# A change to a kernel

A Trainium2 kernel in Tile for eight cores. Each change is traced through the code before it is run; then its result is given, and at the end why.

## The inputs

From the reference program:

~~~python
D_MODEL = 1024
BATCH = 1
SEQ = 1024
DEPTH = 2
CTX_LEN = 256
GRID_W = 64
ROPE_THETA = 10000.0
NORM_EPS = 1e-6
RET_HEADS = 4
RET_DK = 32
RET_DV = 64
RET_CHUNK = 128
RET_WIDTH = RET_HEADS * RET_DV
MLA_HEADS = 8
MLA_Q_RANK = 384
MLA_KV_RANK = 256
MLA_NOPE = 64
MLA_ROPE = 32
MLA_DV = 64
MLA_SCALE = (MLA_NOPE + MLA_ROPE) ** -0.5
ATTN_BLOCK = 128
MLA_WIDTH = MLA_HEADS * MLA_DV
POOL_WINDOWS = (2, 4, 8, 16)
POOL_GROUP = 64
POOL_WIDTH = 4 * POOL_GROUP
MIX_WIDTH = RET_WIDTH + MLA_WIDTH + POOL_WIDTH
IN_SECTIONS = (RET_HEADS * RET_DK, RET_HEADS * RET_DK, RET_WIDTH, RET_WIDTH,
               MLA_Q_RANK, MLA_KV_RANK, MLA_ROPE, POOL_WIDTH)
IN_WIDTH = 2 * RET_HEADS * RET_DK + 2 * RET_WIDTH + MLA_Q_RANK + MLA_KV_RANK + MLA_ROPE + POOL_WIDTH
D_FF = 2816
CONV_WIDTH = 3
kernel_name = 'hybrid_ret_mla_pool_prefix_dit'
~~~

The reference program's inputs, by name, type and shape, before any split over the cores:

~~~text
x: bfloat16 [1, 1024, 1024]
c: bfloat16 [1, 1024]
ctx: bfloat16 [1, 256, 1024]
c_ctx: bfloat16 [1024]
w_mod: bfloat16 [2, 1024, 6144]
b_mod: bfloat16 [2, 6144]
norm1_g: bfloat16 [2, 1024]
w_in: bfloat16 [2, 1024, 1696]
ret_decay_f: bfloat16 [2, 4]
ret_decay_b: bfloat16 [2, 4]
mla_q_norm_g: bfloat16 [2, 384]
w_uq: bfloat16 [2, 384, 768]
mla_kv_norm_g: bfloat16 [2, 256]
w_ukv: bfloat16 [2, 256, 1024]
pool_w: bfloat16 [2, 4, 64, 64]
pool_scale: bfloat16 [2, 256]
w_out: bfloat16 [2, 1024, 1024]
norm2_g: bfloat16 [2, 1024]
w_up: bfloat16 [2, 1024, 5632]
conv_w: bfloat16 [2, 3, 5632]
conv_b: bfloat16 [2, 5632]
w_down: bfloat16 [2, 2816, 1024]
final_norm_g: bfloat16 [1024]
~~~

## The kernel

This version passes the check below. Parts that the changes do not touch are left out, as marked.

~~~python
import numpy as np
import ml_dtypes
import concourse.bass as bass
from concourse import mybir
from concourse.bass import ds
from concourse.libnrt import PhysicalAddress, get_dma_mask_from_physical, logical_to_physical_core_id
BF = mybir.dt.bfloat16
F32 = mybir.dt.float32
ALU = mybir.AluOpType
ACT = mybir.ActivationFunctionType
AX = mybir.AxisListType
GROUPS = [list(range(8))]
R8 = ("core_a", "core_b", "hbm")
P = 128
# ... lines 15 to 18 left out
NT = 160
# ... lines 20 to 43 left out
def _tables():
# ... lines 45 to 55 left out
    for r in range(8):
# ... lines 57 to 60 left out
        hc = np.zeros((8, 16, 4, 32), np.float32)
        if r > 0:
            h[r - 1, 8:] = bl[:, 128 * r - 8:128 * r, sl].transpose(1, 0, 2)
            hc[r - 1, 8:] = bc[:, 32 * r - 8:32 * r, sc].transpose(1, 0, 2)
        if r < 7:
            h[r + 1, :8] = bl[:, 128 * r + 128:128 * r + 136, sl].transpose(1, 0, 2)
            hc[r + 1, :8] = bc[:, 32 * r + 32:32 * r + 40, sc].transpose(1, 0, 2)
        pb[r, :, 512:1024] = h.reshape(P, 512)
        pb[r, :, 1152:1280] = hc.reshape(P, 128)
# ... lines 70 to 112 left out
def kernel(tc, ins, outs):
    nc = tc.nc
    out = outs[0]
    V, A, G, T, S = nc.vector, nc.scalar, nc.gpsimd, nc.tensor, nc.sync
# ... lines 117 to 120 left out
    sb = tc.sbuf_pool(name="sb", bufs=1)
    wp = tc.sbuf_pool(name="wp", bufs=NB)
    ps = tc.tile_pool(name="ps", bufs=8, space=bass.MemoryType.PSUM)
    with sb as sb, wp as wp, ps as ps:
        def after(inst, first, sync=False):
            first = getattr(first, "ins", first)
            kind = mybir.DependencyClass.Sync if sync else mybir.DependencyClass.NoSync
            tc.add_manual_dep(inst.ins, first.name, mybir.DependencyInfo(kind, mybir.DependencyReason.DATA), reason="order")
        def tl(shape, dt, name, bufs=None):
            return sb.tile(shape, dt, name=name, tag=name, bufs=bufs or 1)
# ... lines 131 to 141 stand in the diff
        S.dma_start(out=st0[8:16, :], in_=ins["c_ctx"].rearrange("(a f) -> a f", f=128))
        cb = tl([P, 1584], BF, "cb")
        G.dma_start(out=cb[:, 0:128], in_=cb_d[:, 0:128])
        cf = tl([P, 556], F32, "cf")
        G.dma_start(out=cf[:], in_=cf_d[:])
# ... lines 147 to 153 left out
        A.dma_start(out=xin[:], in_=ins["x"][0])
        A.dma_start(out=xcin[:], in_=ins["ctx"][0])
# ... lines 156 to 158 left out
        def stage(key, ap, per, eng):
            n = ap.shape[0]
# ... lines 161 to 163 left out
            while done < n:
# ... lines 165 to 167 left out
                if eng is S:
                    after(d_, streamed[-1])
# ... lines 170 to 173 left out
        stage("bm", rows2(ins["b_mod"]), 48, G)
        stage("n1", rows2(ins["norm1_g"]), 8, G)
        pf = tl([P, 128], F32, "pf")
        G.dma_start(out=pf[:], in_=pf_d[ds(pid, 1)].rearrange("o p f -> p (o f)"))
        stage("kn", rows2(ins["mla_kv_norm_g"]), 2, G)
        stage("qn", rows2(ins["mla_q_norm_g"]), 3, G)
        stage("pl", rows2(ins["pool_scale"]), 2, G)
# ... lines 181 to 190 left out
        def wdma(dst, src):
            i = S.dma_start(out=dst, in_=src)
            streamed.append(i)
            if len(streamed) > AHEAD:
                after(i, streamed[-1 - AHEAD], True)
            while gate:
                after(i, gate.pop(), True)
        def wdma2(dst, src):
            wdma(dst[:, 0:4], src[:, 0:4])
            wdma(dst[:, 4:8], src[:, 4:8])
        def wtile():
            return wp.tile([P, 8, 512], BF, name="w", tag="w", bufs=NB)
# ... lines 203 to 248 left out
        def load_ffn(l):
# ... lines 250 to 257 left out
            dns = []
# ... lines 259 to 266 left out
        ident = cb[:, 0:128]
# ... lines 268 to 270 left out
        ones = tl([P, 3, 128], BF, "ones")
# ... lines 272 to 289 left out
        modT = [tl([P, 48, 2], F32, f"modT{l}") for l in range(2)]
# ... lines 291 to 300 left out
        def gather(dst, src, pat, stream=None):
            with tc.collective(replica_groups=GROUPS, shared_outs=[dst], sems=1) as c:
                inc = c.remote_dma_broadcast_einops(dst, src, remote_sem=c.sems[0], repeat=pat)
                gate.append(c.last_trigger)
                c.wait_inc(c.sems[0], inc, acquire=[dst])
        def a2a(dst, src, pat, **kw):
            with tc.collective(replica_groups=GROUPS, shared_outs=[dst], sems=1) as c:
                inc = c.remote_dma_broadcast_einops(dst, src, remote_sem=c.sems[0], rearrange=pat, **kw)
                c.wait_inc(c.sems[0], inc, acquire=[dst])
# ... lines 310 to 329 left out
        V.tensor_tensor(modT[0][:, 0:16, :], mr0[:].rearrange("p r m a -> p (r m) a"),
# ... lines 331 to 334 left out
        def decay_prelim():
# ... lines 336 to 340 left out
            A.activation(la[:], la[:], ACT.Ln, bias=onec[:])
# ... lines 342 to 350 left out
        def decay_kd(l, step=2):
            if step != 1:
                kd = tl([P, 4, 4], F32, f"kd{l}")
                for i in range(4):
                    (G if l else V).tensor_scalar(kd[:, i, :], lgh[:, l, i % 2, :], cf[:, 544 + i:545 + i], None, ALU.mult)
# ... lines 356 to 358 left out
        def dec_rows(l):
            D = tl([P, 4, 128], BF, f"D{l}")
            TF, TB = tl([P, 4, 128], BF, f"TF{l}"), tl([P, 4, 128], BF, f"TB{l}")
# ... lines 362 to 367 left out
            decs[l] += [D, TF, TB, TC, co, rows]
        def dec_tab(l):
            D, TF, TB, TC, co, rows = decs[l][1:7]
            for dst, r, n in zip((TF, TB, TC), rows, (128, 128, 32)):
                (G if l else V).tensor_tensor(dst[:], r[:, 0:n].unsqueeze(1).to_broadcast([P, 4, n]),
# ... lines 373 to 377 left out
        def dec_e(l, h):
            if h == 0:
                es[l] = sb.tile([P, 2, 4, 128], F32, name="dtmp", tag="W", bufs=1)
            if l:
                if h < 2:
                    G.tensor_tensor(es[l][:, h], cf[:, 128 * h:128 * h + 128].unsqueeze(1).to_broadcast([P, 4, 128]),
                                    lgh[:, l, h, :].unsqueeze(2).to_broadcast([P, 4, 128]), ALU.mult)
                elif h == 2:
                    G.tensor_tensor(es[l][:, 0], es[l][:, 0], es[l][:, 1], ALU.add)
                return
            es0 = es[l][:, 0]
            V.tensor_scalar(es0[:, h, :], cf[:, 0:128], lgh[:, l, 0, h:h + 1], None, ALU.mult)
            V.scalar_tensor_tensor(es0[:, h, :], cf[:, 128:256], lgh[:, l, 1, h:h + 1], es0[:, h, :], ALU.mult, ALU.add)
        def dec_end(l):
# ... lines 392 to 398 stand in the diff
        G.memset(K_aug[96:97, :], 1.0)
        V_aug = tl([P, 10, 128], BF, "V_aug")
        G.memset(V_aug[:, :, 64:128], 1.0)
        HB = tl([P, 10, 8, 4], BF, "HB")
        G.memset(HB[:], 0.0)
        ckv_all = tl([P, 2, 8, NT], BF, "ckv_all")
        kr_all = tl([32, 8, NT], BF, "kr_all")
        ea = tl([P, 2, 256], BF, "ea")
# ... lines 407 to 418 stand in the diff
            sq = tl([P, 8, NT], BF, "sq")
            last_sq[0] = sq
            for q_ in range(4):
                s_ = slice(2 * q_, 2 * q_ + 2)
                if q_ == 3 or (q_ == 1 and n > 128):
                    V.tensor_tensor(sq[:, s_, 0:n], xT[:, s_, 0:n], xT[:, s_, 0:n], ALU.mult)
                else:
                    i = A.activation(sq[:, s_, 0:n], xT[:, s_, 0:n], ACT.Square)
                    if lctp[0] is not None:
                        after(i, lctp[0])
# ... lines 429 to 437 stand in the diff
            if he is not None:
                for c, cols in enumerate((slice(0, 128, 127), slice(128, 160, 31))):
                    o = he[:, :, 2 * c:2 * c + 2]
# ... lines 441 to 447 left out
            def rest(trigger=None):
                xn = sb.tile([P, 8, NT], F32, name="xn", tag="yT", bufs=1)
                for q_ in range(4):
                    s_ = slice(2 * q_, 2 * q_ + 2)
                    i = (G if q_ == 3 and (he is None or n == 128) else V).tensor_tensor(xn[:, s_, 0:n], xT[:, s_, 0:n], rs[:, 0:n].unsqueeze(1).to_broadcast([P, 2, n]), ALU.mult)
                    if hl is not None:
                        after(i, hl)
# ... lines 455 to 459 left out
                if n > 128:
                    xcn = sb.tile([P, 8, 32], F32, name="xcn", tag="ctp", bufs=1)
                    for h_ in (slice(0, 4), slice(4, 8)):
                        c_ = xcn[:, h_, :]
                        i = G.tensor_tensor(c_, xn[:, h_, 128:n], a[:, h_, 1:2].to_broadcast([P, 4, n - 128]), ALU.mult)
                        if trigger is not None:
                            after(i, trigger)
                        G.tensor_tensor(outap(h_, 1), c_, sh[:, h_, 1:2].to_broadcast([P, 4, n - 128]), ALU.add)
                return lv, la_
            return rest
        def scale_vec(l, which, key):
            a = tl([P, 8, 2], F32, f"a{which}{l}")
            s0 = 8 if which == 1 else 32
            V.tensor_scalar_add(a[:], modT[l][:, s0:s0 + 8, :], 1.0)
            V.tensor_tensor(a[:], a[:], vec(f"{key}{l}", 8).unsqueeze(2).to_broadcast([P, 8, 2]), ALU.mult)
            return a
        def mixer(l, win, sm, last):
            nq = 128 if last else 160
# ... lines 478 to 480 left out
            Gst = sb.tile([P, 8, 4, 64], BF, name="Gst", tag="wm0", bufs=1)
            cq_all = tl([P, 3, 8, NT], BF, "cq_all")
            shared = [ckv_all[:], kr_all[:], cq_all[:], Gst[:], ea[:]]
# ... lines 484 to 489 stand in the diff
                for k in range(8):
                    T.matmul(po, lhsT=wt[:, k, c0:c0 + m], rhs=hT[:, k, 0:n], start=(k == 0), stop=(k == 7))
            def lat_sum(pt, n, nt, onesi):
                sq = tl([P, 3, NT], BF, "lsq", 2)
                A.activation(sq[:, 0:nt, 0:n], pt[:, 0:nt, 0:n], ACT.Square)
                pn = pa([P, NT])
                def rest(gkey, dst):
                    for k in range(nt):
                        T.matmul(pn[:, 0:n], lhsT=ones[:, onesi, :], rhs=sq[:, k, 0:n], start=(k == 0), stop=(k == nt - 1))
                    rs = tl([P, NT], F32, "lrs", 2)
                    rstd_from(rs[:, 0:n], pn[:, 0:n])
                    gv = vec(gkey, nt)
                    for k in range(nt):
                        V.scalar_tensor_tensor(dst[:, k, 0:n], pt[:, k, 0:n], gv[:, k:k + 1], rs[:, 0:n], ALU.mult, ALU.mult)
                return rest
            ckv, cq, kr = tl([P, 2, NT], BF, "ckv"), tl([P, 3, NT], BF, "cq"), tl([32, NT], BF, "kr")
# ... lines 506 to 508 left out
            qkT = tl([P, 2, NT], BF, "qkT")
# ... lines 510 to 515 left out
            yB = sb.tile([P, 4, NT], BF, name="yB", tag="yT", bufs=1)
            yA = tl([P, 4, NT], BF, "yA")
            gt, ge = tl([P, 2, NT], F32, "gt"), tl([P, 2, NT], F32, "ge")
            qb = tl([P, 3, 4, NT], BF, "qb")
            def keys(lo, hi):
                pn = pa([64, 512])
                for k in range(2):
                    rhs = ccf[:, k, :] if lo == 1024 else ckv_all[:, k, lo // 128:hi // 128, 0:128]
                    T.matmul(pn[:, 0:hi - lo], lhsT=wukv[:, k, 0:64], rhs=rhs, start=(k == 0), stop=(k == 1))
                A.copy(K_aug[0:64, lo:hi], pn[:, 0:hi - lo])
            def queries(r0, r1, c):
                ts_ = slice(128, 160) if c else slice(0, 128)
# ... lines 528 to 535 left out
                A.copy(qd[0:64, r0:r1, :], pq2[0:64])
                V.tensor_tensor(qd[64:96, r0:r1, :], q1[64:96, 0:m].rearrange("p (r t) -> p r t", t=w_),
                                q1[96:128, 0:m].rearrange("p (r t) -> p r t", t=w_), ALU.add)
            def vals(lo, hi):
                pv = pa([P, 5, 64])
                for i in range(lo, hi):
                    for k in range(2):
                        lw = ckv_all[:, k, i, 0:128] if i < 8 else ccf[:, k, 128 * i - 1024:128 * i - 896]
                        T.matmul(pv[:, i - lo, :], lhsT=lw, rhs=wukv[:, k, 64:128], start=(k == 0), stop=(k == 1))
                A.copy(V_aug[:, lo:hi, 0:64], pv[:])
            gps = [None]
            def gate_in(m):
                if m == 0:
                    gps[0] = pa([P, 2, NT])
                proj(gps[0][:, m, 0:nq], wd, 128 * m, 128, nq)
            def gate_copy():
                A.copy(gt[:, :, 0:nq], gps[0][:, :, 0:nq])
                G.tensor_scalar(ge[:, :, 0:nq], gt[:, :, 0:nq], -80.0, None, ALU.max)
            def gate_exp(func=ACT.Exp):
                A.activation(ge[:, :, 0:nq], ge[:, :, 0:nq], func, scale=-1.0 if func is ACT.Exp else 1.0,
                             bias=onec[:] if func is ACT.Ln else 0.0)
            def gate_out():
                G.tensor_tensor(gt[:, :, 0:nq], gt[:, :, 0:nq], ge[:, :, 0:nq], ALU.mult)
            with tc.manual_schedule(engines={ENG.PE, ENG.DVE, ENG.Activation, ENG.Pool}):
                def row_max(qs_, pieces):
# ... lines 561 to 567 stand in the diff
                            return
                        V.tensor_reduce(nms[:, i:i + 1], p1[:, 0:hi - lo], AX.X, ALU.max, negate=True)
                        if i == len(pieces) - 1:
                            V.tensor_reduce(nm[:], nms[:, 0:len(pieces)], AX.X, ALU.min)
                    def place():
                        pr = pa([P, 128])
                        T.matmul(pr[96:97, :], lhsT=nm[:], rhs=ident, start=True, stop=True, tile_position=(0, 96))
                        A.copy(Q_aug[96:97, qs_], pr[96:97, :])
                    return [lambda i=i, p=p: chunk(i, *p) for i, p in enumerate(pieces)], place
                tiles, cst = {}, {}
                def open_tile(r):
                    tiles[r] = row_max(slice(128 * r, 128 * r + 128), ((0, 512), (512, 1024), (1024, 1280)))
# ... lines 580 to 583 left out
                with tc.collective(replica_groups=GROUPS, shared_outs=shared, sems=3) as cc:
                    def send(dst, src, pat, sem):
                        return cc.remote_dma_broadcast_einops(dst, src, remote_sem=cc.sems[sem], repeat=pat)
                    warm(8 if l == 0 else 6)
# ... lines 588 to 590 left out
                    pk = pa([P, 2, NT])
# ... lines 592 to 594 left out
                    pkr = pa([64, NT])
                    for k in range(8):
                        T.matmul(pkr[:], lhsT=wkr[:, k, :], rhs=hT[:, k, :], start=(k == 0), stop=(k == 7))
# ... lines 598 to 601 left out
                    kt1, kt2 = tl([32, NT], F32, "kt1"), tl([32, NT], F32, "kt2")
# ... lines 603 to 611 left out
                    pq = pa([P, 3, NT])
                    for m in range(3):
                        proj(pq[:, m, 0:nq], wb, 128 * m, 128, nq)
                    if l == 0:
                        dec_rows(0)
                    cq_rest = lat_sum(pq, nq, 3, 1)
# ... lines 618 to 620 left out
                    i1 = send(cq_all[:, :, :, 0:nq], cq[:, :, 0:nq], "R p a t -> S p a R t", 1)
# ... lines 622 to 631 left out
                    G.tensor_copy(K_aug[64:96, 1024:1280].rearrange("p (r t) -> p r t", r=8), kr_all[:, :, 128:160])
                    cc.wait_inc(cc.sems[1], i1, acquire=[cq_all[:]])
                    pl_ = pa([P, 512])
                    for k in range(8):
                        T.matmul(pl_[:], lhsT=hT[:, k, 0:128], rhs=wc[:, k, :], start=(k == 0), stop=(k == 7))
                    m0 = 1 if last else 0
                    pcf = pa([P, 4, 32])
                    for m in range(m0, 4):
                        for k in range(8):
                            T.matmul(pcf[:, m, :], lhsT=wc[:, k, 128 * m:128 * m + 128], rhs=hT[:, k, 128:160], start=(k == 0), stop=(k == 7))
# ... lines 642 to 653 left out
                    A.copy(vt[:], pl_[:, 256:512])
                    A.copy(cft[:, m0:4], pcf[:, m0:4])
                    if not last:
                        A.copy(qkT[:, :, 128:160], pcf[:, 0:2])
                    kd = decs[l][0]
                    kw, kwc = tl([P, 2, 128], BF, "kw"), tl([32, 2, 128], BF, "kwc")
                    for f in range(2):
                        G.tensor_tensor(kw[:, f, :].rearrange("p (h d) -> p h d", h=4), qk[:, 128:256].rearrange("p (h d) -> p h d", h=4),
# ... lines 662 to 668 stand in the diff
                    t1 = open_tile(1)
                    ne = 1 if last else 2
                    nm_ = 4 if last else 6
                    pp = pa([P, 256])
                    for k in range(8):
                        T.matmul(pp[:], lhsT=hT[:, k, 0:128], rhs=wd[:, k, 256:512], start=(k == 0), stop=(k == 7))
                    A.copy(xp[:], pp[:])
                    if not last:
                        pcx = pa([P, 2, 32])
                        for m in range(2):
                            for k in range(8):
                                T.matmul(pcx[:, m, :], lhsT=wd[:, k, 256 + 128 * m:384 + 128 * m], rhs=hT[:, k, 128:160], start=(k == 0), stop=(k == 7))
                        A.copy(cft[:, 4:6], pcx[:])
# ... lines 682 to 684 left out
                    T.transpose(ptr[:, 0, :], qk[:, 0:128], ident)
                    T.transpose(ptr[:, 1, :], qk[:, 128:256], ident)
                    A.copy(qkT[:, :, 0:128], ptr[:])
                    ptc = pa([32, 5, 128], BF)
                    for m in range(1, nm_):
                        T.transpose(ptc[:, m - 1, :], cft[:, m, :], ident)
                    A.copy(kvc[:].rearrange("p (m f) -> p m f", m=3), ptc[:, 0:3])
                    if not last:
                        A.copy(xc[:].rearrange("p (m f) -> p m f", m=2), ptc[:, 3:5])
                    for f in range(2):
                        G.tensor_tensor(kwc[:, f, :].rearrange("p (h d) -> p h d", h=4), kvc[:, 0:128].rearrange("p (h d) -> p h d", h=4),
# ... lines 696 to 707 left out
                    A.copy(ed[:, 0:ne], pe[:, 0:ne])
                    i2 = send(ea[:, 0:ne, :], ed[:, 0:ne, :], "R p a f -> S (R p) a f", 2)
                    pst = pa([P, 4, 64])
                    for i, (kk, vv) in enumerate(((kw, vt), (kwc, vc))):
                        for h in range(4):
                            hs = slice(32 * h, 32 * h + 32)
# ... lines 714 to 716 left out
                    A.copy(st[:], pst[:])
# ... lines 718 to 727 left out
                    D, TF, TB, TC, co = decs[l][1:6]
                    qTb = qkT[:, 0, 0:128].unsqueeze(1).to_broadcast([P, 4, 128])
                    for i, t_ in enumerate((TQ, TF, TB)):
                        G.tensor_tensor(qb[:, i, :, 0:128], qTb, t_[:], ALU.mult)
                    if not last:
                        qTc = qkT[:, 0, 128:160].unsqueeze(1).to_broadcast([P, 4, 32])
                        for i, t_ in enumerate((TQ[:, :, 0:32], TF[:, :, 0:32], TC[:])):
                            G.tensor_tensor(qb[:, i, :, 128:160], qTc, t_, ALU.mult)
                    cc.wait_inc(cc.sems[2], i2, acquire=[Gst[:], ea[:]])
                Ss = AD = ADc = pO = dT = pS = pd = None
                def ret_scores():
                    nonlocal AD, ADc
# ... lines 740 to 746 stand in the diff
                        ADc = tl([32, 4, 32], BF, "ADc")
                        V.tensor_tensor(ADc[:], pA2[:], D[0:32, :, 0:32], ALU.mult)
                nk = 2 if last else 4
                W = tl([P, 8, 6, 64], BF, "W")
                def weigh():
                    for j, (s0, kind) in enumerate(((0, 0), (24, 1), (8, 2), (32, 3), (16, 2), (40, 3))[:nk + 2]):
                        G.tensor_tensor(W[:, :, j, :], Gst[:, :, kind, :], co[:, s0:s0 + 8].unsqueeze(2).to_broadcast([P, 8, 64]), ALU.mult)
# ... lines 754 to 761 left out
                def ret_prefix(part):
# ... lines 763 to 766 left out
                    o = slice(2, 4) if part == 2 else slice(0, 2)
                    if part < 2 or not last:
                        for r in range(8):
                            T.matmul(pS[:, o, :], lhsT=ident, rhs=W[:, r, 2 * part:2 * part + 2, :], start=(part == 0 and r == 0),
                                     stop=(part > 0 and r == 7), skip_group_check=True)
                    if part == 2:
                        A.copy(Ss[:, 0:nk, :], pS[:, 0:nk, :])
                def ret_sum(heads_):
                    nonlocal pO
                    pO = pa([P, 2, NT])
                    parts = [(h, slice((h % 2) * 64, (h % 2) * 64 + 64), (0, (h % 2) * 64)) for h in range(4)]
                    seq = []
                    for h, o, tp in parts:
                        po, hs = pO[o, h // 2, 0:128], slice(64 * h, 64 * h + 64)
                        seq += [(po, vt[:, hs], AD[:, h, :], tp), (po, Ss[:, 0, :], qb[:, 1, h, 0:128], tp), (po, Ss[:, 1, :], qb[:, 2, h, 0:128], tp)]
                        if not last:
                            po = pO[o, h // 2, 128:160]
                            seq += [(po, Ss[:, 2, :], qb[:, 1, h, 128:160], tp), (po, Ss[:, 3, :], qb[:, 2, h, 128:160], tp)]
                    if not last:
                        for h, o, tp in parts:
                            seq.append((pO[o, h // 2, 128:160], vc[:, 64 * h:64 * h + 64], ADc[:, h, :], tp))
                    halves(seq)
                osq, ors = tl([P, 2, NT], BF, "osq"), tl([P, 2, NT], F32, "ors")
# ... lines 790 to 796 stand in the diff
                def ret_out():
                    V.tensor_tensor(ors[:, :, 0:nq], ors[:, :, 0:nq], gt[:, :, 0:nq], ALU.mult)
                    V.tensor_tensor(yB[:, 0:2, 0:nq], pO[:, :, 0:nq], ors[:, :, 0:nq], ALU.mult)
                def pool_in(gs_):
                    nonlocal dT
                    pd = pa([P, 2, NT])
                    parts = [(g, slice((g % 2) * 64, (g % 2) * 64 + 64), (0, (g % 2) * 64), slice(64 * g, 64 * g + 64)) for g in range(4)]
# ... lines 804 to 813 left out
                    dT = tl([P, 2, NT], BF, "dT")
                    A.copy(dT[:, :, 0:nq], pd[:, :, 0:nq])
                def pool_out():
                    py = pa([P, 2, NT])
                    for i in range(2):
                        T.matmul(py[:, i, 0:nq], lhsT=wpl[:, i, :], rhs=dT[:, i, 0:nq], start=True, stop=True)
                    for i in range(2):
                        A.activation(yB[:, 2 + i, 0:nq], py[:, i, 0:nq], ACT.Copy, scale=vec(f"pl{l}", 2)[:, i:i + 1])
# ... lines 822 to 829 stand in the diff
                            for i in range(2):
                                kt = kts[2 * kp + i]
                                T.matmul(p2[:, i, :], lhsT=K_aug[:, 128 * kt:128 * kt + 128], rhs=Q_aug[:, qs_], start=True, stop=True)
                            pts[kp] = tl([P, 2, 256], BF, "pT", 4)
                            A.activation(pts[kp][:], p2[:], ACT.Exp, scale=SCALE)
                        def values(kp):
# ... lines 836 to 845 stand in the diff
                                        kt = 2 * kp + i
                                        T.matmul(pts["pv"][:, qi, :], lhsT=pts[kp][:, i, 128 * qi:128 * qi + 128], rhs=V_aug[:, kt, 0:65],
                                                 start=(kt == 0 and qi == 0), stop=(kt == 9), skip_group_check=True)
                                return
                            for i in range(2):
                                n_ = 2 * kp + i
                                T.matmul(pts["pv"][:], lhsT=V_aug[:, kts[n_], :], rhs=pts[kp][:, i, :],
                                         start=(n_ == 0), stop=(n_ == len(kts) - 1))
                        def recip():
                            pts["rc"] = tl([64, 256], F32, "rc", 2)
                            A.activation(pts["rc"][:], pts["pv"][64:128, :], ACT.Ln)
                            A.activation(pts["rc"][:], pts["rc"][:], ACT.Exp, scale=-1.0)
                        def norm(g):
                            rcl = tl([P, 2], F32, "rcl", 2)
                            V.reciprocal(rcl[:], pts["pv"][:, :, 64])
                            V.tensor_tensor(ysend[:, 2 * g:2 * g + 2, :], pts["pv"][:, :, 0:64], rcl[:].unsqueeze(2).to_broadcast([P, 2, 64]), ALU.mult)
                        def finish():
                            V.tensor_tensor(dst, pts["pv"][0:64, :], pts["rc"][:], ALU.mult)
                        return scores, values, recip, finish, norm
                    def mod_send():
                        return cc.remote_dma_broadcast_einops(mr1[:], ms1[:], remote_sem=cc.sems[2], repeat="R p m a -> S p R m a")
                    if l == 0:
# ... lines 868 to 874 stand in the diff
                        def ctx_send():
                            hc[3]()
                            cst["inc"] = cc.remote_dma_broadcast_einops(ycr[:], ycs[:], remote_sem=cc.sems[1],
                                                                        rearrange="R (a p) S t -> S (R p) a t", sizes={"a": 4})
                    plan, first = {}, {}
                    def at(t, *ops):
                        plan.setdefault(t, []).extend(ops)
                    for j in range(3, 18):
                        t = (j - 3) * 14 // 15
                        first[t] = first.get(t, []) + [chunks[j]]
                        if j % 3 == 2:
                            at(t + 1, tiles[j // 3 + 2][1])
# ... lines 887 to 914 stand in the diff
                            at(14, lambda h=h: dec_e(1, h))
                    wo = wouts[l]
                    op = [None] * 8
                    def out_part(m):
                        if m == 0:
# ... lines 920 to 926 stand in the diff
                    for m in range(4):
                        at(18 + m if m else 18, lambda m=m: out_part(m))
                    for t in range(22):
                        run(first.get(t, []))
                        if t < 20:
                            heads[t // 5][0](t % 5)
                        if t >= 2:
                            g = (t - 2) // 5
                            heads[g][1]((t - 2) % 5)
                            if (t - 2) % 5 == 4:
                                heads[g][4](g)
# ... lines 938 to 945 left out
                    if l == 0:
                        pt = pa([P, 3, 128], BF, tag="v")
                        for i in range(1, 4):
                            n = (126, 128, 128, 120)[i]
# ... lines 950 to 958 stand in the diff
                        cc.wait_inc(cc.sems[1], cst["inc"], acquire=[ycr[:]])
                        G.tensor_copy(yA[:, :, 128:160], ycr[:])
                    cc.wait_inc(cc.sems[0], i0, acquire=[yr[:]])
# ... lines 962 to 964 left out
                for a_ in range(4):
                    T.transpose(ptm[:, a_, :], yr2[:, a_].rearrange("p r f -> p (r f)"), ident)
                V.tensor_copy(yA[:, :, 0:128], ptm[:])
                if not last:
                    mod_add(modT[0][:, 16:48, :], mr1, "bm0", 16, 4)
                if l == 0:
                    dec_end(1)
                for m in range(8):
                    for k in range(4):
                        T.matmul(op[m][:, 0:nq], lhsT=wo[0][:, k, 128 * m:128 * m + 128], rhs=yA[:, k, 0:nq], start=False, stop=(k == 3),
                                 skip_group_check=True)
                ctp = tl([P, 8, 32], F32, "ctp")
                for ms in ((0, 1), (2,), (3,), (4,), (5,), (6,), (7,)):
                    for m in ms:
                        V.scalar_tensor_tensor(xT[:, m, 0:128], op[m][:, 0:128], modT[l][:, 16 + m, 0:1], xT[:, m, 0:128], ALU.mult, ALU.add)
                    if not last:
                        for m in ms:
                            lctp[0] = A.activation(ctp[:, m, :], op[m][:, 128:160], ACT.Copy, scale=modT[l][:, 16 + m, 1:2])
# ... lines 983 to 986 left out
                    mod_rest_mm()
        def layer(l, win, sm, last):
            nq = 128 if last else 160
# ... lines 990 to 996 stand in the diff
                cc.wait_inc(cc.sems[0], i0, acquire=[HB[:]])
                if l == 0:
                    i1 = cc.remote_dma_broadcast_einops(mr2[:], ms2[:], remote_sem=cc.sems[1], repeat="R p m a -> S p R m a")
                    cc.wait_inc(cc.sems[1], i1, acquire=[mr2[:]])
            if l == 0:
                mod_add(modT[1][:], mr2, "bm1", 0, 6)
            V.tensor_copy(h2e[:, :, 0:1], HB[:, ds(pid, 1), :, 1:2].rearrange("p o k e -> p (o k) e"))
            lastc = V.tensor_copy(h2e[:, :, 129:130], HB[:, ds(pid + 2, 1), :, 0:1].rearrange("p o k e -> p (o k) e"))
            if not last:
                V.tensor_copy(h2e[:, :, 130:131], HB[:, ds(pid, 1), :, 3:4].rearrange("p o k e -> p (o k) e"))
                lastc = V.tensor_copy(h2e[:, :, 163:164], HB[:, ds(pid + 2, 1), :, 2:3].rearrange("p o k e -> p (o k) e"))
            ne_ = 130 if last else 164
            no = ne_ - 2
            after(A.preload_act_table_set("silu_and_others"), ends[1])
            ups, dns = ffns[l]
            act = sb.tile([P, 22, 162], BF, name="act", tag="cq_all", bufs=1)
            cbv = vec(f"cb{l}", 44)
            cwv = [vec(f"cw{3 * l + k}", 44) for k in range(3)]
            for j in range(22):
# ... lines 1016 to 1022 stand in the diff
                    m = j + 22 * ab
                    t = tl([P, 162], F32, "cv", 4)
                    o = tl([P, 162], BF, f"co_{ab}", 4)
                    A.activation(t[:, 0:no], pu[:, 1:1 + no], ACT.Identity, scale=cwv[1][:, m:m + 1], bias=cbv[:, m:m + 1])
                    V.scalar_tensor_tensor(t[:, 0:no], pu[:, 0:no], cwv[0][:, m:m + 1], t[:, 0:no], ALU.mult, ALU.add)
                    V.scalar_tensor_tensor(o[:, 0:no], pu[:, 2:2 + no], cwv[2][:, m:m + 1], t[:, 0:no], ALU.mult, ALU.add)
                    cv.append(o)
                lsilu = A.activation(cv[0][:, 0:no], cv[0][:, 0:no], ACT.Silu)
                lmul = G.tensor_tensor(act[:, j, 0:no], cv[0][:, 0:no], cv[1][:, 0:no], ALU.mult)
# ... lines 1032 to 1042 stand in the diff
                        ym = sb.tile([P, 8, 128], BF, name="ym", tag="hT", bufs=1)
                        sqm = sb.tile([P, 8, 128], BF, name="sqm", tag="sq", bufs=1)
                    A.activation(ym[:, m, :], xT[:, m, 0:128], ACT.Copy, scale=vec("fn0", 8)[:, m:m + 1])
                    V.tensor_tensor(sqm[:, m, :], xT[:, m, 0:128], xT[:, m, 0:128], ALU.mult)
                else:
                    V.scalar_tensor_tensor(xT[:, m, 128:160], po[:, 130:162], modT[l][:, 40 + m, 1:2], xT[:, m, 128:160], ALU.mult, ALU.add)
            after(A.preload_act_table_set("natural_log_exp_and_others"), lsilu)
            if last:
                for m in range(8):
                    T.transpose(pts[m // 4][:, m % 4, :], ym[:, m, :], ident)
                for m in range(8):
                    T.matmul(pn[:], lhsT=sqm[:, m, :], rhs=ones[:, 0, 0:1], start=(m == 0), stop=(m == 7), skip_group_check=True)
                return pts, pn
# ... lines 1056 to 1081 left out
        def mod_add(dst, src, key, m0, n):
            V.tensor_tensor(dst.rearrange("p (r m) a -> p r m a", r=8), src[:],
                            vec(key, 48)[:, m0:m0 + 8 * n].rearrange("p (r m) -> p r m", r=8).unsqueeze(3).to_broadcast([P, 8, n, 2]), ALU.add)
        layer(0, wins[0], sms[0], False)
        pts, pn = layer(1, wins[1], sms[1], True)
        rs = tl([P, 1], F32, "rsf")
        rstd_from(rs[:], pn[:])
        ob = [sb.tile([P, 512], BF, name=f"ob{i}", tag=("xcin", "xin")[i], bufs=1) for i in range(2)]
        oall = [ffns[1][0][7 + i][:].rearrange("p r a b -> p r (a b)") for i in range(2)]
        A.activation(ob[0][:], pts[0][:].rearrange("p a b -> p (a b)"), ACT.Copy, scale=rs[:, 0:1])
        V.tensor_scalar(ob[1][:], pts[1][:].rearrange("p a b -> p (a b)"), rs[:, 0:1], None, ALU.mult)
        with tc.collective(replica_groups=GROUPS, shared_outs=oall, sems=2) as cc:
            for arm in tc.SwitchCoreId([mybir.EngineType.Pool]):
                rank = arm.logical % 8
                first = arm.logical - rank
                def phys(r):
                    return logical_to_physical_core_id(first + r, arm.node_id_4, trn_type="TRN2")
                def mask(r):
                    return get_dma_mask_from_physical(phys(r), phys(0))
                dst = PhysicalAddress.from_phys(phys(0))
                for i in range(2):
                    cc.remote_dma(oall[i][:, rank, :], ob[i][:], remote_sem=cc.sems[i], pid=dst.pnc, routing_id=dst.rid,
# ... lines 1104 to 1109 left out
~~~

## The check

Each version is built for the chip and then run in the instruction-level simulator with its race detector on. The run must end, and the outputs must be finite and agree with the reference within bounds. A version can fail by a data race, a semaphore race, a deadlock, NaN or inf, wrong values, a read of memory that it has not written, or a refusal by the build. The simulator fills memory that was never written with NaN and refuses most reads of bytes that still belong to an earlier tile. Tile gives a tile its slot at its first write; tiles of one tag take their slots in the order in which the code first writes them, while other ready work may be reordered; a deadlock over slots is found when the kernel is built.

## Change 1, to the kernel above

~~~diff
--- before.py
+++ after.py
@@ -131,11 +131,11 @@
         turn = [0, False]
         def pa(shape, dt=F32, tag=None):
             if tag is None:
-                tag = "a" if turn[1] else "asasv"[turn[0] % 5]
+                tag = "a" if turn[1] else "asv"[turn[0] % 3]
                 turn[0] += not turn[1]
-            return ps.tile(shape, dt, name="pa", tag=tag, bufs={"a": 2, "s": 2, "v": 1}[tag])
+            return ps.tile(shape, dt, name="pa", tag=tag, bufs=2)
         def pb_(shape, dt=F32):
-            return ps.tile(shape, dt, name="pb_", tag="b", bufs=3)
+            return ps.tile(shape, dt, name="pb_", tag="b", bufs=2)
         A.preload_act_table_set("natural_log_exp_and_others")
         st0 = tl([32, 128], BF, "st0")
         S.dma_start(out=st0[0:8, :], in_=ins["c"][0].rearrange("(a f) -> a f", f=128))
@@ -392,7 +392,6 @@
             A.activation(decs[l][1][:], es[l][:, 0], ACT.Exp)
             co = decs[l][5]
             V.tensor_tensor(co[:], co[:], pf[:, 80:128], ALU.mult)
-        hT = tl([P, 8, NT], BF, "hT")
         h2e = tl([P, 8, 164], BF, "h2e")
         K_aug = sb.tile([97, 1280], BF, name="K_aug", tag="xin", bufs=1)
         Q_aug = sb.tile([97, 1280], BF, name="Q_aug", tag="xcin", bufs=1)
@@ -407,12 +406,14 @@
         def rstd_from(dst, psum):
             A.activation(dst, psum, ACT.Ln, bias=epsc[0:dst.shape[0], :])
             A.activation(dst, dst, ACT.Exp, scale=-0.5)
-        def warm(n, rhs=None):
+        def warm(n, rhs=None, first=None):
             if rhs is None:
                 rhs = last_sq[0][:, 0:4, 0:128]
             pw = pa([P, 4, 128])
             for _ in range(n):
-                T.matmul(pw[:], lhsT=ident, rhs=rhs, start=True, stop=True)
+                i = T.matmul(pw[:], lhsT=ident, rhs=rhs, start=True, stop=True)
+                if first is not None:
+                    after(i, first)
         last_sq = [None]
         lctp = [None]
         def modnorm(n, a, sh, outap, he=None, keep=0):
@@ -429,9 +430,9 @@
             lctp[0] = None
             pn = pa([P, NT])
             for k in range(8):
-                T.matmul(pn[:, 0:n], lhsT=ones[:, 0, :], rhs=sq[:, k, 0:n], start=(k == 0), stop=(k == 7))
+                lm = T.matmul(pn[:, 0:n], lhsT=ones[:, 0, :], rhs=sq[:, k, 0:n], start=(k == 0), stop=(k == 7))
             if keep:
-                warm(keep)
+                warm(keep, first=lm)
             rs = tl([P, NT], F32, "rs")
             rstd_from(rs[:, 0:n], pn[:, 0:n])
             hl = None
@@ -484,6 +485,7 @@
             if l == 0:
                 decay_prelim()
             a1 = scale_vec(l, 1, "n1")
+            hT = tl([P, 8, NT], BF, "hT")
             ends = modnorm(160, a1, modT[l][:, 0:8, :], lambda k, c: hT[:, k, 128 * c:128 + 32 * c], keep=7 if l else 0)()
             wkr = tl([P, 8, 64], BF, "wkr")
             def proj(po, wt, c0, m, n):
@@ -561,7 +563,7 @@
                     nms = tl([P, 4], F32, "nms", 4)
                     nm = tl([P, 1], BF, "nm", 4)
                     def chunk(i, lo, hi):
-                        p1 = pb_([P, 512])
+                        p1 = pb_([P, 512]) if turn[1] or i < 2 else pa([P, 512], tag="v")
                         T.matmul(p1[:, 0:hi - lo], lhsT=Q_aug[0:96, qs_], rhs=K_aug[0:96, lo:hi], start=True, stop=True)
                         if len(pieces) == 1:
                             V.tensor_reduce(nm[:], p1[:, 0:hi - lo], AX.X, ALU.max, negate=True)
@@ -662,7 +664,12 @@
                                         kd[:, f, :].unsqueeze(2).to_broadcast([P, 4, 32]), ALU.mult)
                     keys(0, 512)
                     keys(512, 1024)
+                    gate_in(0)
                     keys(1024, 1280)
+                    gate_in(1)
+                    gate_copy()
+                    if l == 0:
+                        warm(2)
                     queries(0, 4, 0)
                     queries(4, 8, 0)
                     run(open_tile(0))
@@ -740,7 +747,9 @@
                     pA = pa([P, 4, 128])
                     T.matmul(pA[:], lhsT=qkT[:, 1, 0:128], rhs=qb[:, 0, :, 0:128], start=True, stop=True)
                     AD = tl([P, 4, 128], BF, "AD")
-                    V.tensor_tensor(AD[:], pA[:], D[:], ALU.mult)
+                    sc_ = sb.tile([P, 4, 128], F32, name="scf", tag="hT", bufs=1)
+                    A.copy(sc_[:], pA[:])
+                    G.tensor_tensor(AD[:], sc_[:], D[:], ALU.mult)
                     if not last:
                         pA2 = pa([32, 4, 32])
                         T.matmul(pA2[:], lhsT=qkT[:, 1, 128:160], rhs=qb[:, 0, :, 128:160], start=True, stop=True)
@@ -790,7 +799,7 @@
                 def ret_sq():
                     A.activation(osq[:, :, 0:nq], pO[:, :, 0:nq], ACT.Square)
                 def ret_norm():
-                    pn2 = pa([P, 2, NT])
+                    pn2 = pb_([P, 2, NT])
                     for i in range(2):
                         T.matmul(pn2[:, i, 0:nq], lhsT=blk64, rhs=osq[:, i, 0:nq], start=True, stop=True)
                     rstd_from(ors[:, :, 0:nq], pn2[:, :, 0:nq])
@@ -822,8 +831,7 @@
                 ycr = tl([P, 4, 32], BF, "ycr")
                 ysend, yr = tl([P, 8, 64], BF, "ysend"), tl([P, 8, 64], BF, "yr")
                 with tc.collective(replica_groups=GROUPS, shared_outs=[yr[:]] + ([] if last else [ycr[:]]) + ([] if last or l else [mr1[:]]), sems=1 if last else 3) as cc:
-                    pvt = [None]
-                    def attend(qs_, kts, dst, slot=None):
+                    def attend(qs_, kts, dst):
                         pts = {}
                         def scores(kp):
                             p2 = pa([P, 2, 256], tag="s")
@@ -836,10 +844,8 @@
                             if kp == 0:
                                 if dst is not None:
                                     pts["pv"] = pa([P, 256])
-                                elif slot == 0:
-                                    pvt[0] = pa([P, 3, 2, 65], tag="v")
-                                if dst is None:
-                                    pts["pv"] = pvt[0][:, slot % 3]
+                                else:
+                                    pts["pv"] = pa([P, 2, 65], tag="v")
                             if dst is None:
                                 for i in range(2):
                                     for qi in range(2):
@@ -868,7 +874,7 @@
                         cst["mod"] = mod_send()
                     weigh()
                     turn[1] = True
-                    heads = [attend(slice(256 * g, 256 * g + 256), list(range(10)), None, g) for g in range(4)]
+                    heads = [attend(slice(256 * g, 256 * g + 256), list(range(10)), None) for g in range(4)]
                     if not last:
                         ycs = tl([64, 8, 32], BF, "ycs")
                         hc = attend(slice(1024, 1280), [8, 9], ycs[:].rearrange("p s t -> p (s t)"))
@@ -887,28 +893,25 @@
                     at(1, tiles[2][1])
                     if not last:
                         at(1, lambda: queries(0, 8, 1))
-                    at(1, lambda: gate_in(0))
-                    at(2, lambda: gate_in(1))
-                    at(3, gate_copy)
                     at(4, ret_scores)
-                    at(10, gate_exp)
-                    at(11, lambda: gate_exp(ACT.Ln))
-                    at(12, gate_exp)
-                    at(13, gate_out)
+                    at(3, gate_exp)
+                    at(5, lambda: gate_exp(ACT.Ln))
+                    at(6, gate_exp)
+                    at(9, gate_out)
                     at(5, lambda: pool_in((0, 1)))
                     at(7, pool_out)
                     for i in range(3):
                         at(8 + i, lambda i=i: ret_prefix(i))
                     if not last:
                         ct = [row_max(slice(1024 + 128 * j, 1152 + 128 * j), ((1024, 1280),)) for j in range(2)]
-                        at(10, *ct[0][0], *ct[1][0])
-                        at(11, ct[0][1], ct[1][1])
-                        at(12, lambda: hc[0](0))
-                        at(13, lambda: hc[1](0), hc[2])
-                        at(14, ctx_send)
-                    at(14, lambda: ret_sum((0, 1)), ret_sq)
-                    at(15, ret_norm)
-                    at(17, ret_out)
+                        at(8, *ct[0][0], *ct[1][0])
+                        at(9, ct[0][1], ct[1][1])
+                        at(10, lambda: hc[0](0))
+                        at(11, lambda: hc[1](0), hc[2])
+                        at(12, ctx_send)
+                    at(12, lambda: ret_sum((0, 1)), ret_sq)
+                    at(14, ret_norm)
+                    at(15, ret_out)
                     if l == 0:
                         at(14, lambda: decay_kd(1, 0))
                         for h in range(4):
@@ -920,7 +923,7 @@
                             b_ = pb_([P, 2, NT])
                             op[0], op[1] = b_[:, 0, :], b_[:, 1, :]
                         elif m > 1:
-                            op[m] = pb_([P, NT]) if m < 4 else pa([P, NT], tag="as"[m % 2])
+                            op[m] = pb_([P, NT]) if m < 3 else pa([P, NT], tag="vasas"[m - 3])
                         for n_, k in enumerate((6, 7, 4, 5)):
                             T.matmul(op[m][:, 0:nq], lhsT=wo[1][:, k - 4, 128 * m:128 * m + 128], rhs=yB[:, k - 4, 0:nq],
                                      start=(n_ == 0 and m != 1), stop=False, skip_group_check=True)
@@ -950,9 +953,10 @@
                             T.transpose(pt[:, i - 1, 0:n], stg[i][0:n, :], ident[0:n, 0:n])
                         V.tensor_copy(vT[:, 1:3, :], pt[:, 0:2])
                         V.tensor_copy(vT[:, 3, 0:120], pt[:, 2, 0:120])
-                    pw = pa([P, 4, 128], tag="v")
-                    for _ in range(2 if l == 0 else 4):
-                        T.matmul(pw[:], lhsT=ident, rhs=last_sq[0][:, 0:4, 0:128], start=True, stop=True)
+                    else:
+                        pw = pa([P, 4, 128], tag="v")
+                        for _ in range(3):
+                            T.matmul(pw[:], lhsT=ident, rhs=last_sq[0][:, 0:4, 0:128], start=True, stop=True)
                     turn[1] = False
                     if not last:
                         cc.wait_inc(cc.sems[2], cst["mod"], acquire=[mr1[:]])
@@ -990,7 +994,7 @@
             mixer(l, win, sm, last)
             a2 = scale_vec(l, 2, "n2")
             he = tl([P, 8, 4], BF, "he")
-            norm_rest = modnorm(nq, a2, modT[l][:, 24:32, :], lambda k, c: h2e[:, k, 131:163] if c else h2e[:, k, 1:129], he, 8 if l == 0 else 6)
+            norm_rest = modnorm(nq, a2, modT[l][:, 24:32, :], lambda k, c: h2e[:, k, 131:163] if c else h2e[:, k, 1:129], he, 10 if l == 0 else 12)
             with tc.collective(replica_groups=GROUPS, shared_outs=[HB[:]] + ([mr2[:]] if l == 0 else []), sems=2 if l == 0 else 1) as cc:
                 i0 = cc.remote_dma_broadcast_einops(HB[:, 1:9], he[:], remote_sem=cc.sems[0], repeat="R p k e -> S p R k e")
                 ends = norm_rest(cc.last_trigger)
@@ -1016,7 +1020,7 @@
                 wt = ups[j // 2]
                 cv = []
                 for ab in range(2):
-                    pu = (pb_ if (2 * j + ab) % 8 in (2, 5, 7) else pa)([P, 164])
+                    pu = (pb_ if (2 * j + ab) % 4 == 3 else pa)([P, 164])
                     for k in range(8):
                         T.matmul(pu[:, 0:ne_], lhsT=wt[:, k, ab, 128 * (j % 2):128 * (j % 2) + 128], rhs=h2e[:, k, 0:ne_],
                                  start=(k == 0), stop=(k == 7))
@@ -1032,11 +1036,18 @@
             if last:
                 pts = [pb_([P, 4, 128], BF) for _ in range(2)]
                 pn = pb_([P, 1])
+            pos = {}
+            def down(m, k0, k1):
+                if k0 == 0:
+                    pos[m] = pa([P, 162])
+                for k in range(k0, k1):
+                    T.matmul(pos[m][:, 0:no], lhsT=dns[k // 4][:, k % 4, 128 * m:128 * m + 128], rhs=act[:, k, 0:no],
+                             start=(k == 0), stop=(k == 21))
+            for m in range(4):
+                down(m, 0, 16)
             for m in range(8):
-                po = pa([P, 162])
-                for k in range(22):
-                    T.matmul(po[:, 0:no], lhsT=dns[k // 4][:, k % 4, 128 * m:128 * m + 128], rhs=act[:, k, 0:no],
-                             start=(k == 0), stop=(k == 21))
+                down(m, 16 if m < 4 else 0, 22)
+                po = pos[m]
                 V.scalar_tensor_tensor(xT[:, m, 0:128], po[:, 0:128], modT[l][:, 40 + m, 0:1], xT[:, m, 0:128], ALU.mult, ALU.add)
                 if last:
                     if m == 0:
~~~

### Trace

1. The diff, hunk by hunk.
 - `pa` rotates "asv" instead of "asasv". Tag buffer counts become a 2, s 2, v 2, and `pb_` drops to `bufs=2`.
 - `hT = tl(...)` moves from kernel scope into `mixer`.
 - `warm` gains `first`, and `modnorm` passes its last sum matmul `lm`.
 - `chunk` takes tag v for its third piece before `turn[1]` is set.
 - `gate_in`/`gate_copy` move up between the `keys` calls, with a `warm(2)` for layer 0.
 - `ret_scores` copies `pA` to `sc_` (tag "hT", F32) and multiplies on GpSimd.
 - `ret_norm` uses `pb_`. `attend` loses `slot`, and each group has its own v tile.
 - Plan times move earlier. `out_part` uses b for m<3, then "vasas".
 - The tail `pw` becomes the `else` of `if l == 0`. The keep counts change.
 - FFN `pu` uses b one time in four. `down` splits the 22-step loop, with the first 16 steps of m = 0..3 issued ahead.

2. Bank total. Before: a 2 + s 2 + v 1 + b 3 = 8. After: 2 + 2 + 2 + 2 = 8. The Trainium skill gives 8 banks of 2 KiB per partition. The largest tile is [P,512] F32 = 2048 bytes, so the total fits. What each tag must hold live at once remains to be checked.

3. `hT` and `sc_`. `hT` is 8*160*2 = 2560 bytes and `sc_` is 4*128*4 = 2048, so the tag does not grow. Does a read of `hT` come after `sc_` is written at t=4? The printed readers are `proj`, `pl_`, `pcf`, `pp`, `pcx` and `pkr`. `gate_in`, the only one that was in the plan, now runs before `queries`. All precede t=4 on the tensor queue, so `A.copy(sc_[:], pA[:])` gets the slot once they finish. The GpSimd multiply reads SBUF only, which is legal. `AD` is read at t=12 by `ret_sum`. Nothing fails here.

4. Gate chain. `gate_copy` writes `gt` and `ge`. The three `gate_exp` calls run at 3, 5 and 6 as Exp, Ln, Exp; `gate_out` is at 9 and `ret_out` at 15. The order is preserved, and `gps[0]` is released by `gate_copy` after its two projections. The load lines of `wd` are left out.

5. Tag a in the plan phase. `pS` lives from t=8 to t=10, the context `pv` from 11 to 12, and `pO` from 12 to 15. The `place` tiles come at 2, 5, 8, 11 and 14 and are copied out at once. At t=12 `finish` is issued before `pO` is allocated, so a slot is available. At t=14 `pO` holds one slot and `pr` uses the other. At most two are live.

6. Tag v in the plan phase. The `pv` tiles are first written at t=2, 7, 12 and 17 and released by `norm` at 6, 11, 16 and 21. `out_part(3)` at t=21 can take the slot of g=2, leaving that of g=3 for `pt` or `pw`. The line allocating `ptm` is left out, so its tag is not settled here. Within one `pv` tile, `start=(kt == 0 and qi == 0)` clears the bank's bits and qi=1 overwrites, matching the Trainium skill's account of `has_written`.

7. Tag b in the mixer. The last row-max chunk, j=17, has t = 14*14//15 = 13. `ret_norm` comes at 14. `out_part(0)` at 18 holds one b tile for m=0 and 1, and `out_part(2)` holds the second. Two live tiles match two slots.

8. Tag b in the FFN. `pu` uses b when (2j+ab)%4 == 3: first at j=1, ab=1; mid-loop at j=11, ab=1 (23); last at j=21, ab=1 (43). Each is drained by the activation and the two vector operations, so b is empty again afterwards.

9. Tag b at the end of layer 1. The unchanged lines are `pts = [pb_([P, 4, 128], BF) for _ in range(2)]` and `pn = pb_([P, 1])`: three tiles of tag b. Can one be released before the third is needed?
 - First writes: `T.transpose(pts[m // 4][:, m % 4, :], ym[:, m, :], ident)`. m=0 takes one slot for `pts[0]`, and m=4 takes the other for `pts[1]`.
 - Then `T.matmul(pn[:], lhsT=sqm[:, m, :], ...)` at m=0 is the first write of `pn` and needs a third slot.
 - `pts[0]` is released only after `A.activation(ob[0][:], pts[0]..., ACT.Copy, scale=rs[:, 0:1])`, and `pts[1]` only after `V.tensor_scalar(ob[1][:], pts[1]..., rs[:, 0:1], ...)`.
 - Both read `rs`, and `rs` is written by `rstd_from(rs[:], pn[:])`, which reads `pn`.
 
 So `pn` waits for a release of `pts`, which waits for `rs`, which waits for `pn`. With the former three slots there was no such wait.

10. Can reordering avoid the cycle? The three tiles share one tag and are first written in code order, `pts[0]`, `pts[1]`, `pn`. Even with `pn` first, `pts[0]` would take the second slot, and its own reader does not depend on `pts[1]`; but that order is not the one written. The `return pts, pn` path is printed without a gap, and nothing there evacuates `pts`. The cycle stands on every schedule.

11. `down`. The four early tiles use `pa` tags, with six slots between them. For m<4, k runs 0..15 then 16..21, with start at k=0 and stop at k=21. Each has its own bank, so no other start flag clears its bits. The sums stay right.

12. `warm(first=lm)`. `lm` is the last of eight matmuls on the same queue, and the edge points forward. The tail `else` pairs with the printed `if l == 0:`.

13. Weighing. The `hT` slot, the gate move, the split accumulation and the mixer tags close on printed lines, apart from the hidden `ptm`. The final-norm tiles do not: three mutually dependent live tiles share two b slots. This is certain and is found while the kernel is built, before any value is computed. The forecast is a deadlock over slots.

Verdict before the run: it deadlocks (chance of passing: 3 in 100).

### Result

The version deadlocked.

~~~text
concourse.bass_interp.DeadlockException: Deadlock detected!
Tile pb__4056 (needed by I-4276, InstMatmult from kernel.py::1065) is waiting for a slot of tag 'b' of pool 'ps' (bufs=2); all of that tag's slots are held by pb__4054, pb__4055.
If the tiles on a line above must be live at the same time, raise bufs= for their tag or give some of them another tag.
Core 0, ins I-4277, InstMatmult from kernel.py::1065 deadlocked waiting for instruction I-4276, InstMatmult from kernel.py::1065 to start in instruction I-4277
Core 0, ins I-4278, InstMatmult from kernel.py::1065 deadlocked waiting for instruction I-4277, InstMatmult from kernel.py::1065 to start in instruction I-4278
Core 0, ins I-4285, InstActivation from kernel.py::407 deadlocked waiting for instruction I-4283, InstMatmult from kernel.py::1065 to complete in instruction I-4285
Core 0, ins I-4286, InstActivation from kernel.py::408 deadlocked waiting for instruction I-4285, InstActivation from kernel.py::407 to complete in instruction I-4286
Core 0, ins I-4289, InstActivation from kernel.py::1102 deadlocked waiting for instruction I-4286,
~~~

## Trying a fix

Step 9 found this fault: `pb__4056` is `pn`, first written by I-4276 at line 1065, and `pb__4054` and `pb__4055` are the two `pts` holding `bufs=2`. Lines 407 and 408 are `rstd_from`; the message is cut at 1102. `pn` needs a slot outside tag b.

~~~diff
--- before.py
+++ after.py
@@ -1036,5 +1036,5 @@
             if last:
                 pts = [pb_([P, 4, 128], BF) for _ in range(2)]
-                pn = pb_([P, 1])
+                pn = pa([P, 1], tag="v")
             pos = {}
             def down(m, k0, k1):
~~~

The two `pts` keep tag b, and `pn` takes a v slot after the `pos` tiles of that tag have been read by vector operations that do not need `pn`. The bank total stays 8, and an explicit tag leaves the rotation of `pa` unchanged. The message names no other waiting tile. The remaining risk is a race or a wrong value that the build failure hid, perhaps around left-out lines. Chance of passing: 88 in 100.

The patched version passed the check.

The run confirms that moving `pn` off tag b cures the fault for the check; the patched version was not run on a chip. It adds no manual ordering edge and gives up no part of the change. "`pn` needs a slot outside tag b" is too strong, since writing `pn` before the `pts` tiles would also break the cycle within two slots. No run tested the other hunks alone.

## Why change 1 failed

The rule that decides the case is the one the message states: a tile waits for a free slot of its tag. With the rule that tiles of one tag are first written in code order, it makes a wait on itself whenever the earlier tiles hold all of the tag's slots and the last tile's result is needed to free any of them. Before the change `bufs=3` gave these three tiles a slot each, so that order of writing cost nothing.

On a chip. The build stops while the instructions are being ordered, so no program exists and nothing reaches a chip.

The trace in hindsight. The forecast was right; step 9 decided it, and the order in step 10 is the one that the message bears out.

Step 1 is false in "move up between the `keys` calls": only `gate_in(0)` stands between two of them, while `gate_in(1)` and `gate_copy()` follow the last. No later step rests on that.

Step 5 is false in "The `place` tiles come at 2, 5, 8, 11 and 14": the plan also has `at(1, tiles[2][1])` and, in layer 0, two at t=9 beside `pS`. Each `pr` is copied out at once, so its peak of two still holds.

Step 13 is false in "close on printed lines, apart from the hidden `ptm`": the gate move also rests on the load of `wd`, which step 4 says is left out, and the line that allocates `pS` is not printed either. The forecast did not rest on them.

Steps 4 and 6 left `wd` and `ptm` on left-out lines. The patched version changes only `pn`, so those places passed as they stand, as did the `hT`/`sc_` sharing of step 3, the mixer tags and the split `down`.

To carry over. When a change lowers the buffer count of a tag, in PSUM or in SBUF, list every user of that tag, unchanged code included. Count the tiles that must be live together, following whether the reader that frees one needs a result of the tile still waiting.
